# Feed-forward hidden transposes moved from the tensor engine to 32×32 block transposes on the vector engine, with the unit schedule around them shifted

A Trainium2 kernel in raw Bass, reviewed for correctness before it was run.

## The reference

~~~python
import math
import jax, jax.numpy as jnp
from jax import lax
import numpy as np
D_MODEL = 2048
BATCH = 1
SEQ = 256
DEPTH = 1
MIX_WIDTH = D_MODEL
GROUP_DIM = 128
CONV_WIDTH = MIX_WIDTH // 2
GM_WIDTH = MIX_WIDTH - CONV_WIDTH
CONV_GROUPS = CONV_WIDTH // GROUP_DIM
GM_HEADS = GM_WIDTH // GROUP_DIM
CONV_K = 3
CHUNK = 128
D_FF = 256 * math.ceil(8 * D_MODEL / 3 / 256)
N_MEM = 256
XA_HEADS = 4
XA_HEAD_DIM = D_MODEL // XA_HEADS
IN_COLS = 3 * CONV_WIDTH + 2 * GM_WIDTH
EPS = 1e-6
kernel_name = "hybrid_conv_gmlp_macaron_xattn"
def _rmsnorm(x, g):
    x32 = x.astype(jnp.float32)
    y = x32 * lax.rsqrt(jnp.mean(x32 * x32, axis=-1, keepdims=True) + EPS)
    return (y * g.astype(jnp.float32)).astype(x.dtype)
def _swiglu(x, w_in, w_out):
    gate, up = jnp.split(x @ w_in, 2, axis=-1)
    return (jax.nn.silu(gate) * up) @ w_out
def _causal_dwconv(z, conv_w, conv_b):
    s = z.shape[1]
    zp = jnp.pad(z, ((0, 0), (CONV_K - 1, 0), (0, 0)))
    y = conv_b + conv_w[CONV_K - 1] * z
    for k in range(CONV_K - 1):
        y = y + conv_w[k] * zp[:, k:k + s]
    return y
def _spatial_gating(u, v, g_v, w_s, b_s):
    b, s, _ = v.shape
    vh = v.reshape(b, s // CHUNK, CHUNK, GM_HEADS, GROUP_DIM)
    vh = _rmsnorm(vh, g_v.reshape(GM_HEADS, GROUP_DIM))
    mask = jnp.tril(jnp.ones((CHUNK, CHUNK), dtype=bool))
    w = jnp.where(mask[None], w_s, jnp.zeros_like(w_s)).astype(vh.dtype)
    sg = jnp.einsum('hts,bnshc->bnthc', w, vh) + b_s.T[None, None, :, :, None].astype(vh.dtype)
    return u * sg.reshape(b, s, GM_WIDTH)
def _cross_attention(n, mem_n, w_q, w_k, w_v, w_o):
    b, s, _ = n.shape
    m = mem_n.shape[1]
    q = (n @ w_q).reshape(b, s, XA_HEADS, XA_HEAD_DIM)
    k = (mem_n @ w_k).reshape(b, m, XA_HEADS, XA_HEAD_DIM)
    v = (mem_n @ w_v).reshape(b, m, XA_HEADS, XA_HEAD_DIM)
    scores = jnp.einsum('bshd,bmhd->bhsm', q, k).astype(jnp.float32) * (XA_HEAD_DIM ** -0.5)
    p = jax.nn.softmax(scores, axis=-1).astype(q.dtype)
    o = jnp.einsum('bhsm,bmhd->bshd', p, v).reshape(b, s, XA_HEADS * XA_HEAD_DIM)
    return o @ w_o
def setup_inputs(seed: int = 0) -> dict:
    key = jax.random.key(seed)
    ks = jax.random.split(key, 32)
    f32 = jnp.float32
    def w(k, shape, fan_in):
        return jax.random.normal(k, shape, f32) * (fan_in ** -0.5)
    def gain(k, shape):
        return 1.0 + 0.1 * jax.random.normal(k, shape, f32)
    L = DEPTH
    return {
        "x": jax.random.normal(ks[0], (BATCH, SEQ, D_MODEL), f32),
        "mem": jax.random.normal(ks[1], (BATCH, N_MEM, D_MODEL), f32),
        "g_ffn1": gain(ks[2], (L, D_MODEL)),
        "w_ffn1_in": w(ks[3], (L, D_MODEL, 2 * D_FF), D_MODEL),
        "w_ffn1_out": w(ks[4], (L, D_FF, D_MODEL), D_FF),
        "g_mix": gain(ks[5], (L, D_MODEL)),
        "w_mix_in": w(ks[6], (L, D_MODEL, IN_COLS), D_MODEL),
        "conv_w": w(ks[7], (L, CONV_K, CONV_WIDTH), CONV_K),
        "conv_b": 0.01 * jax.random.normal(ks[8], (L, CONV_WIDTH), f32),
        "g_gm_v": gain(ks[9], (L, GM_WIDTH)),
        "w_spatial": w(ks[10], (L, GM_HEADS, CHUNK, CHUNK), CHUNK),
        "b_spatial": 1.0 + 0.1 * jax.random.normal(ks[11], (L, GM_HEADS, CHUNK), f32),
        "w_mix_out": w(ks[12], (L, MIX_WIDTH, D_MODEL), MIX_WIDTH),
        "g_xattn": gain(ks[13], (L, D_MODEL)),
        "g_mem": gain(ks[14], (L, D_MODEL)),
        "w_xq": w(ks[15], (L, D_MODEL, D_MODEL), D_MODEL),
        "w_xk": w(ks[16], (L, D_MODEL, D_MODEL), D_MODEL),
        "w_xv": w(ks[17], (L, D_MODEL, D_MODEL), D_MODEL),
        "w_xo": w(ks[18], (L, D_MODEL, D_MODEL), D_MODEL),
        "g_ffn2": gain(ks[19], (L, D_MODEL)),
        "w_ffn2_in": w(ks[20], (L, D_MODEL, 2 * D_FF), D_MODEL),
        "w_ffn2_out": w(ks[21], (L, D_FF, D_MODEL), D_FF),
        "g_final": gain(ks[22], (D_MODEL,)),
    }
def reference(x, mem, g_ffn1, w_ffn1_in, w_ffn1_out, g_mix, w_mix_in, conv_w, conv_b,
              g_gm_v, w_spatial, b_spatial, w_mix_out, g_xattn, g_mem, w_xq, w_xk, w_xv,
              w_xo, g_ffn2, w_ffn2_in, w_ffn2_out, g_final):
    h = x
    splits = [CONV_WIDTH, 2 * CONV_WIDTH, 3 * CONV_WIDTH, 3 * CONV_WIDTH + GM_WIDTH]
    for l in range(DEPTH):
        h = h + 0.5 * _swiglu(_rmsnorm(h, g_ffn1[l]), w_ffn1_in[l], w_ffn1_out[l])
        z = _rmsnorm(h, g_mix[l]) @ w_mix_in[l]
        gate_b, gate_c, h_c, u, v = jnp.split(z, splits, axis=-1)
        y_conv = gate_b * _causal_dwconv(gate_c * h_c, conv_w[l], conv_b[l])
        y_gm = _spatial_gating(u, v, g_gm_v[l], w_spatial[l], b_spatial[l])
        h = h + jnp.concatenate([y_conv, y_gm], axis=-1) @ w_mix_out[l]
        h = h + _cross_attention(_rmsnorm(h, g_xattn[l]), _rmsnorm(mem, g_mem[l]),
                                 w_xq[l], w_xk[l], w_xv[l], w_xo[l])
        h = h + 0.5 * _swiglu(_rmsnorm(h, g_ffn2[l]), w_ffn2_in[l], w_ffn2_out[l])
    return _rmsnorm(h, g_final)
_drawn_inputs = setup_inputs
def setup_inputs(seed=0):
    import zlib
    import numpy as np
    out = dict(_drawn_inputs(seed))
    spreads = {}
    factors = {'conv_b': 8.0, 'g_xattn': 8.0, 'g_mem': 5.592, 'g_ffn2': 7.575}
    for name, (base, spread) in spreads.items():
        noise = np.random.default_rng([zlib.crc32(name.encode()), seed]).standard_normal(out[name].shape)
        drawn = base * np.exp(spread * noise) if base else spread * noise
        out[name] = __import__('jax').numpy.asarray(drawn.astype(out[name].dtype))
    for name, factor in factors.items():
        out[name] = (out[name] * factor).astype(out[name].dtype)
    return out
~~~

## The kernel before

This version passed the check below.

Parts that the change does not touch are left out, as marked.

~~~python
from contextlib import ExitStack
import concourse.bass as bass
from concourse import mybir
ALU = mybir.AluOpType
ACT = mybir.ActivationFunctionType
AX_X = mybir.AxisListType.X
F32 = mybir.dt.float32
F32R = mybir.dt.float32r
P = 128
TOK = 2
SEQ = TOK * P
BLK = 512
GW = 2 * BLK
SETW = 4 * BLK
RAW = 4
RING = 4
EPS = 1e-6
XA_HEADS = 4
def starts(steps):
    at, n = {}, 0
    for name, k in steps:
        at[name] = n
        n += k
    return at
def build(nc, x, mem, g_ffn1, w_ffn1_in, w_ffn1_out, g_mix, w_mix_in, conv_w, conv_b, g_gm_v, w_spatial, b_spatial,
          w_mix_out, g_xattn, g_mem, w_xq, w_xk, w_xv, w_xo, g_ffn2, w_ffn2_in, w_ffn2_out, g_final, out):
    D = x.shape[2]
    KD = D // P
    FF = w_ffn1_out.shape[1]
    KF = FF // P
    FG = FF // BLK
    HEADS = w_spatial.shape[1]
    HALF = GW // P
    HD = D // XA_HEADS
    DT = HD // P
    SCALE = float(HD) ** -0.5
    assert KD % RING == 0 and KF % RING == 0 and FG % 2 == 1 and D == 2 * GW and HEADS == HALF
    groups = [(f"ffn1_in{g}", KD) for g in range(FG)] + [("ffn1_out0", KF), ("ffn1_out1", KF)]
    groups += [(n, KD) for n in ("C", "H", "B", "V", "U", "mix_out0", "mix_out1", "q0", "q1", "k0", "k1", "v0", "v1",
                                 "xo0", "xo1")]
    groups += [(f"ffn2_in{g}", KD) for g in range(FG)] + [("ffn2_out0", KF), ("ffn2_out1", KF)]
    UNIT0 = starts(groups)
    UNITS = dict(groups)
    SET = {name: i % 2 for i, (name, _) in enumerate(groups)}
    def done(group):
# ... lines 46 to 48 left out
    TURN = starts([("x0", 4), ("x1", 4)] + f1 + [("ffn1_out0", 4), ("ffn1_out1", 4), ("ws", 2), ("H", 4), ("B", 4),
                  ("U", 4), ("mix_out0", 4), ("memA", 4), ("mix_out1", 4), ("memB", 4), ("q0", 4), ("q1", 4),
                  ("k0", 4), ("p0", 2), ("k1", 4), ("p1", 2), ("xo0", 4), ("xo1", 4)] + f2)
    HI = starts([("x0", 4), ("x1", 4)] + f1 + [("ffn1_out0", 4), ("ffn1_out1", 4), ("U", 4), ("mix_out0", 4),
                ("memA", 4), ("mix_out1", 4), ("memB", 4), ("q0", 4), ("q1", 4), ("k0", 4), ("p0", 2), ("k1", 4),
                ("p1", 2), ("pv0", 4), ("pv1", 4), ("xo0", 4), ("xo1", 4)] + f2)
    TAKEN = starts([("x0", 4), ("x1", 4)] + f1 + [("ffn1_out0", 4), ("ffn1_out1", 4), ("ws", 2), ("U", 4),
                   ("mix_out0", 4), ("memA", 4), ("mix_out1", 4), ("memB", 4), ("q0", 4), ("q1", 4), ("k0", 4),
                   ("p0", 2), ("k1", 4), ("p1", 2), ("pv0", 4), ("pv1", 4), ("xo0", 4), ("xo1", 4)] + f2)
    STAGED = starts([(f"ffn1_in{g}", 2) for g in range(FG)] + [(n, 2) for n in (
        "ffn1_out0", "ffn1_out1", "H", "B", "U", "mix_out0", "mix_out1", "q0", "q1", "k0", "k1", "xo0", "xo1")]
        + [(f"ffn2_in{g}", 2) for g in range(FG)] + [("ffn2_out0", 2), ("ffn2_out1", 2)])
    SQUARED = starts([(n, 2) for n in ("x0", "x1", "ffn1_out0", "ffn1_out1", "mix_out0", "mix_out1", "mem0", "mem1",
                                       "xo0", "xo1", "ffn2_out0", "ffn2_out1")])
    NORM = starts([(n, 1) for n in ("x", "ffn1", "v", "mix", "mem", "xo", "final0", "final1")])
    BASE = (nc.sbuf_base + 31) // 32 * 32
    KB = 1024
# ... lines 66 to 74 left out
    h = put("h", [P, TOK, D], F32)
    xT_hi = put("xT_hi", [P, KD, SEQ], F32R)
    xT_lo = put("xT_lo", [P, KD, SEQ], F32R)
    raw = put("raw", [P, RAW, GW], F32)
    w_hi = put("w_hi", [P, RING, GW], F32R)
    w_lo = put("w_lo", [P, RING, GW], F32R)
    stage = put("stage", [P, TOK, GW], F32)
    scratch = put("scratch", [P, GW], F32)
    ident = put("ident", [P, P], F32)
# ... lines 84 to 97 left out
    ws = put("ws", [P, HEADS, P], F32, at=extra + 4 * KB)
    pT_hi = put("pT_hi", [P, XA_HEADS * 2, SEQ], F32R, at=extra)
    g_fin = put("g_fin", [P, D], F32, at=extra)
    big = extra + 8 * KB
# ... lines 102 to 123 left out
    ROW = starts([(n, k) for n, _, k in vectors])
    NROWS = sum(k for _, _, k in vectors)
    def col(name, k):
        return cols[:, ROW[name] + k:ROW[name] + k + 1]
    with ExitStack() as ctx:
        def sem(name):
            return ctx.enter_context(nc.semaphore(name))
        ps = ctx.enter_context(nc.psum_tensor("ps", [P, 2 * SETW], F32))
# ... lines 132 to 189 left out
        def _(sp):
            def load_units(src, unit0, n):
                for k in range(n):
                    dst = raw[:, k % RAW, :]
                    if len(src(k).shape) == 3:
                        dst = dst.rearrange("p (s n) -> p s n", s=2)
                    if not (isinstance(unit0, int) and unit0 + k < RAW):
                        sp.wait_ge(lo_ready, unit0 + (k - RAW + 1))
                    sp.dma_start(dst, src(k)).then_inc(raw_loaded[k % RAW], 16)
            def load_ffn_in(f, w):
                u0 = UNIT0[f"ffn{f}_in0"]
                load_units(ffn_in_src(w, 0), u0, KD)
                with sp.Fori(0, FG // 2) as i:
                    for j in range(2):
                        load_units(ffn_in_src(w, i * GW + (1 + j) * BLK), i * (2 * KD) + (u0 + (1 + j) * KD), KD)
            def load_pair(name, w, n):
                for c in range(2):
                    load_units(cols_src(w, c * GW), UNIT0[f"{name}{c}"], n)
            xv = x[0].rearrange("(t p) n -> p t n", p=P)
            for c in range(D // BLK):
                sp.dma_start(h[:, :, c * BLK:(c + 1) * BLK], xv[:, :, c * BLK:(c + 1) * BLK]).then_inc(x_loaded[c], 16)
            load_ffn_in(1, w_ffn1_in)
            load_pair("ffn1_out", w_ffn1_out, KF)
            for name, c in (("C", 1), ("H", 2), ("B", 0), ("V", 4), ("U", 3)):
                load_units(cols_src(w_mix_in, c * GW), UNIT0[name], KD)
# ... lines 215 to 223 left out
            load_ffn_in(2, w_ffn2_in)
            load_pair("ffn2_out", w_ffn2_out, KF)
            ov = out[0].rearrange("(t p) n -> p t n", p=P)
            for t in range(TOK):
# ... lines 228 to 241 left out
        def _(act):
            def hi_units(unit0, k0, k1):
                for k in range(k0, k1):
                    act.wait_ge(raw_loaded[k % RAW], unit0 * (16 // RAW) + 16 * (k // RAW + 1))
                    if not (isinstance(unit0, int) and unit0 + k < RING):
                        act.wait_ge(unit_used, unit0 + (k - RING + 1))
                    nc.scalar.activation(w_hi[:, k % RING, :], raw[:, k % RAW, :], ACT.Copy).then_inc(hi_ready, 1)
            def hi_scaled(dst, k0, g, s, name, b0=0, b1=4):
                for b in range(b0, b1):
                    act.wait_ge(turned, TURN[name] + b + 1)
                    for j in range(2):
                        k = 2 * b + j
                        ins = nc.scalar.activation(dst[:, k0 + k, :], bank(s, k * SEQ, SEQ), ACT.Copy, scale=col(g, k0 + k))
                    ins.then_inc(hi_taken, 1)
            def hi_plain(dst, k0, s, banks, ready, first, b0=0):
                for b in range(banks):
                    act.wait_ge(ready, first + b + 1)
                    nc.scalar.activation(dst[:, bass.ds(k0 + 2 * b, 2), :].rearrange("p k t -> p (k t)"),
                                         bank(s, (b0 + b) * BLK, BLK), ACT.Copy).then_inc(hi_taken, 1)
            def squares(src, c, name):
                for t in range(TOK):
                    if SQUARED[name] + t > 0:
                        act.wait_ge(squared, SQUARED[name] + t)
                    nc.scalar.activation(scratch[:, :], src[:, t, c * GW:(c + 1) * GW], ACT.Square,
                                         accum_out=ssq[:, c, t:t + 1]).then_inc(squared, 1)
            def root(norm, n):
                act.wait_ge(ms_ready, NORM[norm] + 1)
                nc.scalar.activation(small[:, 1, 0:n], small[:, 0, 0:n], ACT.Sqrt).then_inc(root_ready, 1)
            def silu(s, used):
                act.wait_ge(unit_used, used)
                for t in range(TOK):
                    nc.scalar.activation(scratch[:, t * BLK:(t + 1) * BLK], bank(s, t * GW, BLK), ACT.Silu,
                                         scale=rstd[:, t:t + 1]).then_inc(silu_ready, 1)
            def resid(name, c, dst, g, first, half):
                hi_units(first, 0, 4)
                act.wait_ge(staged, STAGED[name] + TOK)
                squares(h, c, name)
                hi_units(first, 4, 8)
                hi_scaled(dst, c * HALF, g, half, name)
            def ffn_in(f, norm):
                u0 = UNIT0[f"ffn{f}_in0"]
                act.wait_ge(rstd_ready, NORM[norm] + 1)
                with act.Fori(0, FG // 2) as i:
                    for j in range(2):
                        unit0 = i * (2 * KD) + (u0 + (1 + j) * KD)
                        hi_units(unit0, 0, 4)
                        silu(j, unit0)
                        hi_units(unit0, 4, 8)
                        hi_plain(hidT_hi, i * 8 + 4 * j, j, 2, turned, i * 4 + (TURN[f"ffn{f}_in0"] + 2 * j))
                        hi_units(unit0, 8, KD)
            def ffn_out(f):
                last = f"ffn{f}_in{FG - 1}"
                u0 = UNIT0[f"ffn{f}_out0"]
                hi_units(u0, 0, 4)
                silu(SET[last], u0)
                hi_units(u0, 4, 8)
                hi_plain(hidT_hi, 4 * (FG - 1), SET[last], 2, turned, TURN[last])
                hi_units(u0, 8, KF)
            def load_rows(name, v, k, landed):
                act.dma_start(rows[ROW[name]:ROW[name] + k, :], v.rearrange("(r c) -> r c", c=P)).then_inc(landed, 16)
            load_rows(*vectors[0], gain_loaded)
            act.wait_ge(cols_ready, 1)
            for b in range(4):
                hi_scaled(xT_hi, 0, "g_ffn1", 1, "x0", b, b + 1)
                hi_units(0, b, b + 1)
            for v in vectors[1:]:
                load_rows(*v, rows_loaded)
            act.dma_start(ws[:, :, :], w_spatial[0].rearrange("h t s -> t h s")).then_inc(ws_loaded, 16)
            act.dma_start(g_v[:, :], g_gm_v[0].partition_broadcast(P)).then_inc(gv_loaded, 16)
            for c in range(2):
                act.wait_ge(x_loaded[2 * c], 16)
                act.wait_ge(x_loaded[2 * c + 1], 16)
                squares(h, c, f"x{c}")
            hi_units(0, 4, 7)
            hi_scaled(xT_hi, HALF, "g_ffn1", 1, "x1")
            hi_units(0, 7, 8)
            root("x", TOK)
            hi_units(0, 8, KD)
            ffn_in(1, "x")
            ffn_out(1)
            u = UNIT0["ffn1_out1"]
            resid("ffn1_out0", 0, xT_hi, "g_mix", u, SET["ffn1_out0"])
            hi_units(u, 8, KF)
            u = UNIT0["C"]
            resid("ffn1_out1", 1, xT_hi, "g_mix", u, SET["ffn1_out1"])
            root("ffn1", TOK)
            hi_units(u, 8, KD)
            u = UNIT0["H"]
            hi_units(u, 0, 4)
            act.wait_ge(unit_used, done("C"))
            act.wait_ge(rstd_ready, NORM["ffn1"] + 1)
# ... lines 333 to 338 left out
            for b in range(4):
                act.wait_ge(turned, TURN["H"] + b + 1)
                nc.scalar.activation(zT[:, 2 * b:2 * b + 2, :].rearrange("p k t -> p (k t)"), bank(SET["H"], b * BLK, BLK),
                                     ACT.Copy)
                for k in (2 * b, 2 * b + 1):
                    nc.scalar.activation(convT[:, k, :], bank(SET["H"], k * SEQ, SEQ), ACT.Identity,
                                         scale=col("conv_w", 2 * HALF + k), bias=col("conv_b", k)).then_inc(z_taken, 1)
            hi_units(u, 8, KD)
# ... lines 347 to 357 left out
            act.wait_ge(act_step, TOK)
            act.wait_ge(staged, STAGED["H"] + TOK)
            nc.scalar.activation(c_buf[:, :, :], v_buf[:, :, :], ACT.Square).then_inc(v_squared, 1)
            hi_units(u, 4, 7)
            root("v", TOK * HEADS)
            hi_units(u, 7, 14)
            for hd in range(HEADS):
                if hd % 2 == 0:
                    act.wait_ge(gated, hd // 2 + 1)
                nc.scalar.activation(sg[:, :, hd * P:(hd + 1) * P],
                                     bank(SET["V"], hd * SEQ, SEQ).rearrange("p (t c) -> p t c", t=TOK), ACT.Identity,
                                     bias=col("b_spatial", hd)).then_inc(sg_ready, 1)
            hi_units(u, 14, KD)
            u = UNIT0["mix_out0"]
            hi_units(u, 0, 8)
            hi_plain(yT_hi, HALF, SET["U"], 4, turned, TURN["U"])
            hi_units(u, 8, KD)
            u = UNIT0["mix_out1"]
# ... lines 376 to 433 left out
            hi_units(u, 0, 4)
            act.wait_ge(staged, STAGED["ffn2_out0"] + TOK)
            squares(h, 0, "ffn2_out0")
            hi_units(u, 4, KF)
            for t in range(TOK):
                act.wait_ge(staged, STAGED["ffn2_out1"] + t + 1)
                act.wait_ge(squared, SQUARED["ffn2_out1"] + t)
                nc.scalar.activation(scratch[:, :], h[:, t, GW:D], ACT.Square, accum_out=ssq[:, 1, t:t + 1]).then_inc(squared, 1)
                root(f"final{t}", 1)
                act.wait_ge(gained, TOK + t + 1)
                act.wait_ge(rstd_ready, NORM[f"final{t}"] + 1)
                nc.scalar.activation(h[:, t, GW:D], stage[:, t, :], ACT.Copy, scale=rstd[:, t:t + 1]).then_inc(out_ready[1], 1)
        @block.vector
        def _(dve):
            steps = [0]
            def chain(ins):
                ins.then_inc(dve_step, 1)
                steps[0] += 1
                dve.wait_ge(dve_step, steps[0])
            def lo_units(unit0, k0, k1):
                for k in range(k0, k1):
                    dve.wait_ge(hi_ready, unit0 + (k + 1))
                    nc.vector.tensor_tensor(w_lo[:, k % RING, :], raw[:, k % RAW, :], w_hi[:, k % RING, :].bitcast(F32),
                                            ALU.subtract).then_inc(lo_ready, 1)
            def lo_scaled(dst, hi, k0, g, s, name, b0=0, b1=4):
                for b in range(b0, b1):
                    dve.wait_ge(hi_taken, HI[name] + b + 1)
                    for j in range(2):
                        k = 2 * b + j
                        ins = nc.vector.scalar_tensor_tensor(out=dst[:, k0 + k, :], in0=bank(s, k * SEQ, SEQ),
                                                             scalar=col(g, k0 + k), in1=hi[:, k0 + k, :].bitcast(F32),
                                                             op0=ALU.mult, op1=ALU.subtract)
                    ins.then_inc(taken, 1)
            def lo_plain(dst, hi, k0, s, banks, first, b0=0):
                for b in range(banks):
                    dve.wait_ge(hi_taken, first + b + 1)
                    nc.vector.tensor_tensor(dst[:, bass.ds(k0 + 2 * b, 2), :].rearrange("p k t -> p (k t)"),
                                            bank(s, (b0 + b) * BLK, BLK),
                                            hi[:, bass.ds(k0 + 2 * b, 2), :].rearrange("p k t -> p (k t)").bitcast(F32),
                                            ALU.subtract).then_inc(taken, 1)
            def norm(name, total, count, res):
                ms, rt, inv, t = (small[:, i, 0:res.shape[1]] for i in range(4))
                if isinstance(total, tuple):
                    chain(nc.vector.tensor_tensor(t, total[0], total[1], ALU.add))
                    total = t
                nc.vector.tensor_scalar(ms, total, 1.0 / count, EPS, ALU.mult, ALU.add).then_inc(ms_ready, 1)
                dve.wait_ge(root_ready, NORM[name] + 1)
                chain(nc.vector.reciprocal(inv, rt))
                chain(nc.vector.tensor_tensor(t, inv, inv, ALU.mult))
                chain(nc.vector.tensor_tensor(t, t, ms, ALU.mult))
                chain(nc.vector.tensor_scalar(t, t, -0.5, 1.5, ALU.mult, ALU.add))
                nc.vector.tensor_tensor(res, inv, t, ALU.mult).then_inc(rstd_ready, 1)
                dve.wait_ge(rstd_ready, NORM[name] + 1)
            def add_resid(name, c, coef):
                dve.wait_ge(unit_used, done(name))
                for t in range(TOK):
                    hs = h[:, t, c * GW:(c + 1) * GW]
                    nc.vector.scalar_tensor_tensor(out=hs, in0=bank(SET[name], t * GW, GW), scalar=coef, in1=hs,
                                                   op0=ALU.mult, op1=ALU.add).then_inc(staged, 1)
            def resid(name, c, coef, g, first):
                lo_units(first, 0, 4)
                add_resid(name, c, coef)
                lo_units(first, 4, 8)
                lo_scaled(xT_lo, xT_hi, c * HALF, g, SET[name], name)
            def gate(s, silus):
                for t in range(TOK):
                    dve.wait_ge(silu_ready, silus + t + 1)
                    nc.vector.scalar_tensor_tensor(out=stage[:, t, 0:BLK], in0=bank(s, t * GW + BLK, BLK),
                                                   scalar=rstd[:, t:t + 1], in1=scratch[:, t * BLK:(t + 1) * BLK],
                                                   op0=ALU.mult, op1=ALU.mult).then_inc(staged, 1)
            def ffn_in(f):
                u0 = UNIT0[f"ffn{f}_in0"]
                s0 = (f - 1) * 2 * FG
                with dve.Fori(0, FG // 2) as i:
                    for j in range(2):
                        unit0 = i * (2 * KD) + (u0 + (1 + j) * KD)
                        lo_units(unit0, 0, 4)
                        gate(j, i * 4 + (s0 + 2 * j))
                        lo_units(unit0, 4, 8)
                        lo_plain(hidT_lo, hidT_hi, i * 8 + 4 * j, j, 2, i * 4 + (HI[f"ffn{f}_in0"] + 2 * j))
                        lo_units(unit0, 8, KD)
            def ffn_out(f):
                last = f"ffn{f}_in{FG - 1}"
                u0 = UNIT0[f"ffn{f}_out0"]
                lo_units(u0, 0, 4)
                gate(SET[last], (f - 1) * 2 * FG + 2 * (FG - 1))
                lo_units(u0, 4, 8)
                lo_plain(hidT_lo, hidT_hi, 4 * (FG - 1), SET[last], 2, HI[last])
                lo_units(u0, 8, KF)
            def scaled(name, scale):
                dve.wait_ge(unit_used, done(name))
                for t in range(TOK):
                    nc.vector.tensor_scalar(stage[:, t, :], bank(SET[name], t * GW, GW), scale[:, t:t + 1], None,
                                            ALU.mult).then_inc(staged, 1)
            halves = (ssq[:, 0, :], ssq[:, 1, :])
            dve.wait_ge(rows_turned, 1)
            nc.vector.tensor_copy(cols[:, 0:KD], bank(0, 0, KD)).then_inc(cols_ready, 1)
            dve.wait_ge(cols_ready, 1)
            for b in range(4):
                lo_scaled(xT_lo, xT_hi, 0, "g_ffn1", 1, "x0", b, b + 1)
                lo_units(0, b, b + 1)
            lo_units(0, 4, 7)
            lo_scaled(xT_lo, xT_hi, HALF, "g_ffn1", 1, "x1")
            lo_units(0, 7, 8)
            dve.wait_ge(squared, SQUARED["x1"] + 2)
            norm("x", halves, D, rstd[:, :])
            lo_units(0, 8, 13)
            dve.wait_ge(rows_turned, 2)
            nc.vector.tensor_copy(cols[:, KD:NROWS], bank(1, KD, NROWS - KD)).then_inc(cols_ready, 1)
            dve.wait_ge(cols_ready, 2)
            lo_units(0, 13, KD)
            ffn_in(1)
            ffn_out(1)
            u = UNIT0["ffn1_out1"]
            resid("ffn1_out0", 0, 0.5, "g_mix", u)
            lo_units(u, 8, KF)
            u = UNIT0["C"]
            resid("ffn1_out1", 1, 0.5, "g_mix", u)
            dve.wait_ge(squared, SQUARED["ffn1_out1"] + 2)
            norm("ffn1", halves, D, rstd[:, :])
            lo_units(u, 8, 13)
            for b in range(2):
                dve.wait_ge(turned, TURN["ws"] + b + 1)
                nc.vector.tensor_copy(wsT[:, 4 * b:4 * b + 4, :].rearrange("s h t -> s (h t)"),
                                      bank(SET["ffn1_out1"], b * BLK, BLK)).then_inc(taken, 1)
            lo_units(u, 13, KD)
            lo_units(UNIT0["H"], 0, KD)
# ... lines 561 to 563 left out
            for t in range(TOK):
                dve.wait_ge(c_taken, t + 1)
                nc.vector.scalar_tensor_tensor(out=stage[:, t, :], in0=bank(SET["H"], t * GW, GW), scalar=rstd[:, t:t + 1],
                                               in1=c_buf[:, t, :], op0=ALU.mult, op1=ALU.mult).then_inc(staged, 1)
            lo_units(u, 4, 12)
            dve.wait_ge(z_taken, HALF)
            for shift in (1, 2):
                for k in range(HALF):
                    y = convT[:, k, shift:SEQ]
                    ins = nc.vector.scalar_tensor_tensor(out=y, in0=zT[:, k, 0:SEQ - shift],
                                                         scalar=col("conv_w", (2 - shift) * HALF + k), in1=y,
                                                         op0=ALU.mult, op1=ALU.add)
                    ins.then_inc(conv_done, 1)
                dve.wait_ge(conv_done, HALF * shift)
            lo_units(u, 12, KD)
# ... lines 579 to 582 left out
            cv = convT[:, :, :].rearrange("p k t -> p (k t)")
            dve.wait_ge(turned, TURN["B"] + 4)
            nc.vector.tensor_tensor(cv, cv, bank(SET["B"], 0, SETW), ALU.mult).then_inc(yc_product, 1)
            lo_units(u, 8, 10)
# ... lines 587 to 607 left out
            for t in range(TOK):
                nc.vector.scalar_tensor_tensor(out=stage[:, t, :], in0=bank(SET["U"], t * GW, GW), scalar=rstd[:, t:t + 1],
                                               in1=sg[:, t, :], op0=ALU.mult, op1=ALU.mult).then_inc(staged, 1)
            lo_units(u, 4, 8)
            lo_plain(yT_lo, yT_hi, HALF, SET["U"], 4, HI["U"])
# ... lines 613 to 624 left out
            lo_units(u, 13, KD)
            def turned_qk(name, scale, dst, hi, k0, u):
                lo_units(u, 0, 4)
                scaled(name, scale)
# ... lines 629 to 683 left out
            for t in range(TOK):
                nc.vector.tensor_tensor(h[:, t, 0:GW], h[:, t, 0:GW], g_fin[:, 0:GW], ALU.mult).then_inc(gained, 1)
            lo_units(u, 8, KF)
            for t in range(TOK):
                if t == 0:
# ... lines 689 to 691 left out
                nc.vector.scalar_tensor_tensor(out=h[:, t, GW:D], in0=bank(SET["ffn2_out1"], t * GW, GW), scalar=0.5,
                                               in1=h[:, t, GW:D], op0=ALU.mult, op1=ALU.add).then_inc(staged, 1)
                dve.wait_ge(staged, STAGED["ffn2_out1"] + t + 1)
                nc.vector.tensor_tensor(stage[:, t, :], h[:, t, GW:D], g_fin[:, GW:D], ALU.mult).then_inc(gained, 1)
                dve.wait_ge(squared, SQUARED["ffn2_out1"] + t + 1)
                norm(f"final{t}", (ssq[:, 0, t:t + 1], ssq[:, 1, t:t + 1]), D, rstd[:, t:t + 1])
# ... lines 698 to 700 left out
        def _(pe):
            def mul_units(unit0, n, k0, k1, T_hi, T_lo, s, tiles=tuple(range(TOK))):
                for k in range(k0, k1):
                    pe.wait_ge(lo_ready, unit0 + (k + 1))
                    for t in tiles:
                        for xs, ws_ in ((T_hi, w_hi), (T_hi, w_lo), (T_lo, w_hi)):
                            for b in range(2):
                                ins = nc.tensor.matmul(bank(s, t * GW + b * BLK, BLK), xs[:, k, t * P:(t + 1) * P],
                                                       ws_[:, k % RING, b * BLK:(b + 1) * BLK],
                                                       start=(k == 0 and xs is T_hi and ws_ is w_hi),
                                                       stop=(k == n - 1 and xs is T_lo))
                    if TOK - 1 in tiles:
                        ins.then_inc(unit_used, 1)
                    elif k == n - 1:
                        ins.then_inc(last_tile, 1)
            def turn(src, s, k1, k0=0):
                for k in range(k0, k1):
                    for t in range(TOK):
                        ins = nc.tensor.transpose(bank(s, k * SEQ + t * P, P), src(k, t), ident[:, :])
                    if k % 2 == 1:
                        ins.then_inc(turned, 1)
            def from_stage(k, t):
                return stage[:, t, k * P:(k + 1) * P]
            def from_half(a, c):
                return lambda k, t: a[:, t, c * GW + k * P:c * GW + (k + 1) * P]
            def group(name, T_hi, T_lo, k0, k1, **tiles):
                mul_units(UNIT0[name], UNITS[name], k0, k1, T_hi, T_lo, SET[name], **tiles)
            def mul_split(out, lhs, rhs, first, last):
                for n, (a, b) in enumerate(((0, 0), (0, 1), (1, 0))):
                    ins = nc.tensor.matmul(out, lhs[a], rhs[b], start=first and n == 0, stop=last and n == 2)
                return ins
            def ffn_in(f):
                u0 = UNIT0[f"ffn{f}_in0"]
                with pe.Fori(0, FG // 2) as i:
                    for j in range(2):
                        unit0 = i * (2 * KD) + (u0 + (1 + j) * KD)
                        s = (1 + j) % 2
                        if j == 0:
                            pe.wait_ge(taken, i * 4 + TAKEN[f"ffn{f}_in0"])
                        else:
                            pe.wait_ge(taken, i * 4 + (TAKEN[f"ffn{f}_in0"] + 2))
                        mul_units(unit0, KD, 0, 4, xT_hi, xT_lo, s)
                        pe.wait_ge(staged, i * 4 + (STAGED[f"ffn{f}_in0"] + 2 * j + 2))
                        turn(from_stage, j, 4)
                        mul_units(unit0, KD, 4, KD, xT_hi, xT_lo, s)
            def ffn_out(f):
                last = f"ffn{f}_in{FG - 1}"
                a, b = f"ffn{f}_out0", f"ffn{f}_out1"
                pe.wait_ge(taken, TAKEN[last])
                group(a, hidT_hi, hidT_lo, 0, 4)
                pe.wait_ge(staged, STAGED[last] + TOK)
                turn(from_stage, SET[last], 4)
                group(a, hidT_hi, hidT_lo, 4, KF - 4)
                pe.wait_ge(taken, TAKEN[last] + 2)
                group(a, hidT_hi, hidT_lo, KF - 4, KF)
                group(b, hidT_hi, hidT_lo, 0, 4)
                pe.wait_ge(staged, STAGED[a] + TOK)
                if f == 1:
                    turn(from_half(h, 0), SET[a], HALF)
                    group(b, hidT_hi, hidT_lo, 4, KF)
                else:
                    group(b, hidT_hi, hidT_lo, 4, KF - RING)
                    for t in range(TOK):
                        group(b, hidT_hi, hidT_lo, KF - RING, KF, tiles=(t,))
            def resid(name, c, first, T_hi, T_lo, before):
                pe.wait_ge(taken, before)
                group(first, T_hi, T_lo, 0, 4)
                pe.wait_ge(staged, STAGED[name] + TOK)
                turn(from_half(h, c), SET[name], HALF)
                group(first, T_hi, T_lo, 4, 8)
            pe.wait_ge(ident_ready, 1)
            pe.wait_ge(gain_loaded, 16)
            nc.tensor.transpose(bank(0, 0, KD), rows[0:KD, :], ident[0:KD, 0:KD]).then_inc(rows_turned, 1)
            for q in range(2):
                pe.wait_ge(x_loaded[q], 16)
                turn(from_half(h, 0), 1, 4 * q + 4, 4 * q)
            pe.wait_ge(cols_ready, 1)
            for b in range(2):
                pe.wait_ge(taken, TAKEN["x0"] + b + 1)
                group("ffn1_in0", xT_hi, xT_lo, 2 * b, 2 * b + 2)
            pe.wait_ge(taken, TAKEN["x0"] + 4)
            for q in range(2):
                pe.wait_ge(x_loaded[2 + q], 16)
                turn(from_half(h, 1), 1, 4 * q + 4, 4 * q)
            group("ffn1_in0", xT_hi, xT_lo, 4, 8)
            pe.wait_ge(taken, TAKEN["x1"] + 4)
            group("ffn1_in0", xT_hi, xT_lo, 8, 9)
            pe.wait_ge(rows_loaded, 16 * (len(vectors) - 1))
            nc.tensor.transpose(bank(1, 0, NROWS), rows[0:NROWS, :], ident[0:NROWS, 0:NROWS]).then_inc(rows_turned, 1)
            group("ffn1_in0", xT_hi, xT_lo, 9, KD)
            pe.wait_ge(cols_ready, 2)
            ffn_in(1)
            ffn_out(1)
            resid("ffn1_out1", 1, "C", xT_hi, xT_lo, TAKEN["ffn1_out0"] + 4)
            pe.wait_ge(taken, TAKEN["ffn1_out1"] + 4)
            group("C", xT_hi, xT_lo, 8, 9)
            pe.wait_ge(ws_masked, 1)
            for hd in range(HEADS):
                ins = nc.tensor.transpose(bank(SET["ffn1_out1"], hd * P, P), ws[:, hd, :], ident[:, :])
                if hd % 4 == 3:
                    ins.then_inc(turned, 1)
            group("C", xT_hi, xT_lo, 9, KD)
            pe.wait_ge(taken, TAKEN["ws"] + 2)
            group("H", xT_hi, xT_lo, 0, KD)
            pe.wait_ge(c_taken, TOK)
            group("B", xT_hi, xT_lo, 0, 4)
            pe.wait_ge(staged, STAGED["H"] + TOK)
            turn(from_stage, SET["H"], HALF)
            group("B", xT_hi, xT_lo, 4, KD)
            pe.wait_ge(z_taken, HALF)
            group("V", xT_hi, xT_lo, 0, 4)
            pe.wait_ge(staged, STAGED["B"] + TOK)
            turn(from_stage, SET["B"], HALF)
            group("V", xT_hi, xT_lo, 4, KD)
            pe.wait_ge(yc_product, 1)
            group("U", xT_hi, xT_lo, 0, 10)
            pe.wait_ge(vn_ready, TOK)
            for hd in range(HEADS):
                ins = nc.tensor.matmul(bank(SET["V"], hd * SEQ, SEQ), wsT[:, hd, :], v_buf[:, :, hd * P:(hd + 1) * P],
                                       start=True, stop=True)
                if hd % 2 == 1:
                    ins.then_inc(gated, 1)
            group("U", xT_hi, xT_lo, 10, KD)
            pe.wait_ge(sg_ready, HEADS)
            pe.wait_ge(yc_ready, 1)
            group("mix_out0", yT_hi, yT_lo, 0, 4)
            pe.wait_ge(staged, STAGED["U"] + TOK)
            turn(from_stage, SET["U"], HALF)
            group("mix_out0", yT_hi, yT_lo, 4, 8)
            pe.wait_ge(taken, TAKEN["U"] + 4)
# ... lines 831 to 834 left out
            pe.wait_ge(mem_loaded, 16)
            turn(from_half(mem_nat, 0), SET["mix_out0"], HALF)
            group("mix_out1", yT_hi, yT_lo, 9, KD)
            resid("mix_out1", 1, "q0", xT_hi, xT_lo, TAKEN["memA"] + 4)
            pe.wait_ge(taken, TAKEN["mix_out1"] + 4)
            group("q0", xT_hi, xT_lo, 8, 9)
            turn(from_half(mem_nat, 1), SET["mix_out1"], HALF)
            group("q0", xT_hi, xT_lo, 9, KD)
            def turned_group(name, T_hi, T_lo, before, running, k1):
                pe.wait_ge(taken, before)
                group(running, T_hi, T_lo, 0, 4)
                pe.wait_ge(staged, STAGED[name] + TOK)
                turn(from_stage, SET[name], HALF)
                group(running, T_hi, T_lo, 4, k1)
            def scores(pair):
                pe.wait_ge(taken, TAKEN[f"k{pair}"] + 4)
                for j in range(4):
                    for d in range(DT):
                        k = pair * HALF + (j // 2) * DT + d
                        tok = slice((j % 2) * P, (j % 2 + 1) * P)
                        ins = mul_split(bank(SET[f"k{pair}"], j * SEQ, SEQ), (qT_hi[:, k, tok], qT_lo[:, k, tok]),
                                        (kT_hi[:, k, :], kT_lo[:, k, :]), d == 0, d == DT - 1)
                ins.then_inc(scored, 1)
            def turn_probs(pair):
                pe.wait_ge(probs_ready, pair + 1)
                for hd in range(2):
                    for m in range(2):
                        for t in range(TOK):
                            at = (hd * 2 + t) * SEQ + m * P
                            ins = nc.tensor.transpose(bank(SET[f"k{pair}"], GW + (hd * 2 + m) * SEQ + t * P, P),
                                                      scratch[:, at:at + P], ident[:, :])
                    ins.then_inc(turned, 1)
            def attend(pair):
                pe.wait_ge(v_split, TOK * (pair + 1))
                pe.wait_ge(taken, TAKEN[f"p{pair}"] + 2)
                for d in range(2 * DT):
# ... lines 871 to 875 left out
                    if d % 2 == 1:
                        ins.then_inc(pv_done, 1)
            turned_group("q0", xT_hi, xT_lo, TAKEN["memB"] + 4, "q1", KD)
            turned_group("q1", memT_hi, memT_lo, TAKEN["q0"] + 4, "k0", KD)
# ... lines 880 to 904 left out
_INS = ["x", "mem", "g_ffn1", "w_ffn1_in", "w_ffn1_out", "g_mix", "w_mix_in", "conv_w", "conv_b", "g_gm_v", "w_spatial",
        "b_spatial", "w_mix_out", "g_xattn", "g_mem", "w_xq", "w_xk", "w_xv", "w_xo", "g_ffn2", "w_ffn2_in",
        "w_ffn2_out", "g_final"]
def kernel(**inputs):
# ... lines 909 to 913 left out
    for name in _INS:
        a = np.ascontiguousarray(inputs[name])
        arrays[f"in_{name}"] = a
        args.append(nc.dram_tensor(f"in_{name}", a.shape, mybir.dt.from_np(a.dtype), kind="ExternalInput").ap())
    shape = arrays["in_x"].shape
    args.append(nc.dram_tensor("out_0", shape, F32, kind="ExternalOutput").ap())
# ... lines 920 to 923 left out
~~~

## The change

The tensor engine is the busy engine in the two feed-forward blocks, so the transposes of the gated hidden tile are taken off it. The vector engine now turns `stage` into the same two PSUM banks with 32×32 block transposes: sixteen instructions per group, issued as four quadrants with one weight unit's low-part split between them. The scalar engine's `hi_plain` and the vector engine's `lo_plain` move from after unit 8 to after unit 11, so that the turned data is ready when they reach it. The tensor engine then runs its matmul units without a break.

~~~diff
--- before.py
+++ after.py
@@ -8,8 +8,9 @@
 F32R = mybir.dt.float32r
 P = 128
 TOK = 2
 SEQ = TOK * P
+Q = 32
 BLK = 512
 GW = 2 * BLK
 SETW = 4 * BLK
 RAW = 4
@@ -285,19 +286,19 @@
                     for j in range(2):
                         unit0 = i * (2 * KD) + (u0 + (1 + j) * KD)
                         hi_units(unit0, 0, 4)
                         silu(j, unit0)
-                        hi_units(unit0, 4, 8)
+                        hi_units(unit0, 4, 11)
                         hi_plain(hidT_hi, i * 8 + 4 * j, j, 2, turned, i * 4 + (TURN[f"ffn{f}_in0"] + 2 * j))
-                        hi_units(unit0, 8, KD)
+                        hi_units(unit0, 11, KD)
             def ffn_out(f):
                 last = f"ffn{f}_in{FG - 1}"
                 u0 = UNIT0[f"ffn{f}_out0"]
                 hi_units(u0, 0, 4)
                 silu(SET[last], u0)
-                hi_units(u0, 4, 8)
+                hi_units(u0, 4, 11)
                 hi_plain(hidT_hi, 4 * (FG - 1), SET[last], 2, turned, TURN[last])
-                hi_units(u0, 8, KF)
+                hi_units(u0, 11, KF)
             def load_rows(name, v, k, landed):
                 act.dma_start(rows[ROW[name]:ROW[name] + k, :], v.rearrange("(r c) -> r c", c=P)).then_inc(landed, 16)
             load_rows(*vectors[0], gain_loaded)
             act.wait_ge(cols_ready, 1)
@@ -494,8 +495,16 @@
                 lo_units(first, 0, 4)
                 add_resid(name, c, coef)
                 lo_units(first, 4, 8)
                 lo_scaled(xT_lo, xT_hi, c * HALF, g, SET[name], name)
+            def turn_quadrant(q, s, tiles):
+                for j in range(P // Q):
+                    dst = bank(s, 0, tiles * SEQ).rearrange("p (k t b) -> p t k b", t=TOK, b=P)
+                    src = stage[:, :, 0:tiles * P].rearrange("p t (k c) -> p t k c", c=P)
+                    ins = nc.vector.transpose(dst[j * Q:(j + 1) * Q, :, :, q * Q:(q + 1) * Q],
+                                              src[q * Q:(q + 1) * Q, :, :, j * Q:(j + 1) * Q])
+                if q == P // Q - 1:
+                    ins.then_inc(turned, tiles // 2)
             def gate(s, silus):
                 for t in range(TOK):
                     dve.wait_ge(silu_ready, silus + t + 1)
                     nc.vector.scalar_tensor_tensor(out=stage[:, t, 0:BLK], in0=bank(s, t * GW + BLK, BLK),
@@ -508,19 +517,29 @@
                     for j in range(2):
                         unit0 = i * (2 * KD) + (u0 + (1 + j) * KD)
                         lo_units(unit0, 0, 4)
                         gate(j, i * 4 + (s0 + 2 * j))
-                        lo_units(unit0, 4, 8)
+                        lo_units(unit0, 4, 5)
+                        dve.wait_ge(staged, i * 4 + (STAGED[f"ffn{f}_in0"] + 2 * j + TOK))
+                        for q in range(P // Q):
+                            turn_quadrant(q, j, BLK // P)
+                            lo_units(unit0, 5 + q, 6 + q)
+                        lo_units(unit0, 9, 11)
                         lo_plain(hidT_lo, hidT_hi, i * 8 + 4 * j, j, 2, i * 4 + (HI[f"ffn{f}_in0"] + 2 * j))
-                        lo_units(unit0, 8, KD)
+                        lo_units(unit0, 11, KD)
             def ffn_out(f):
                 last = f"ffn{f}_in{FG - 1}"
                 u0 = UNIT0[f"ffn{f}_out0"]
                 lo_units(u0, 0, 4)
                 gate(SET[last], (f - 1) * 2 * FG + 2 * (FG - 1))
-                lo_units(u0, 4, 8)
+                lo_units(u0, 4, 5)
+                dve.wait_ge(staged, STAGED[last] + TOK)
+                for q in range(P // Q):
+                    turn_quadrant(q, SET[last], BLK // P)
+                    lo_units(u0, 5 + q, 6 + q)
+                lo_units(u0, 9, 11)
                 lo_plain(hidT_lo, hidT_hi, 4 * (FG - 1), SET[last], 2, HI[last])
-                lo_units(u0, 8, KF)
+                lo_units(u0, 11, KF)
             def scaled(name, scale):
                 dve.wait_ge(unit_used, done(name))
                 for t in range(TOK):
                     nc.vector.tensor_scalar(stage[:, t, :], bank(SET[name], t * GW, GW), scale[:, t:t + 1], None,
@@ -738,20 +757,14 @@
                         if j == 0:
                             pe.wait_ge(taken, i * 4 + TAKEN[f"ffn{f}_in0"])
                         else:
                             pe.wait_ge(taken, i * 4 + (TAKEN[f"ffn{f}_in0"] + 2))
-                        mul_units(unit0, KD, 0, 4, xT_hi, xT_lo, s)
-                        pe.wait_ge(staged, i * 4 + (STAGED[f"ffn{f}_in0"] + 2 * j + 2))
-                        turn(from_stage, j, 4)
-                        mul_units(unit0, KD, 4, KD, xT_hi, xT_lo, s)
+                        mul_units(unit0, KD, 0, KD, xT_hi, xT_lo, s)
             def ffn_out(f):
                 last = f"ffn{f}_in{FG - 1}"
                 a, b = f"ffn{f}_out0", f"ffn{f}_out1"
                 pe.wait_ge(taken, TAKEN[last])
-                group(a, hidT_hi, hidT_lo, 0, 4)
-                pe.wait_ge(staged, STAGED[last] + TOK)
-                turn(from_stage, SET[last], 4)
-                group(a, hidT_hi, hidT_lo, 4, KF - 4)
+                group(a, hidT_hi, hidT_lo, 0, KF - 4)
                 pe.wait_ge(taken, TAKEN[last] + 2)
                 group(a, hidT_hi, hidT_lo, KF - 4, KF)
                 group(b, hidT_hi, hidT_lo, 0, 4)
                 pe.wait_ge(staged, STAGED[a] + TOK)
~~~

## The check

The check is the build for the chip, then a run in the instruction-level simulator with its race detector on. The run must end, and the outputs must be finite and agree with the reference within bounds. The ways it can end:

A. it passes
B. a data race: two accesses to the same memory (SBUF, PSUM or DRAM) that nothing orders, a PSUM bank conflict among them
C. a semaphore race: a wait that different increments can meet, or an increment or clear that is not ordered with a wait and can change what the wait sees
D. deadlock or hang: instructions wait on each other for ever, whether the build finds the cycle, the simulator stops, or the run times out
E. NaN or inf turns up in an output or on the way
F. wrong values: finite, but they differ from the reference by more than the check allows
G. a read of memory that was never written or still holds another tile's data, or an access out of bounds
H. the build refuses the kernel: no space, an operand or instruction that the hardware rules do not allow, or a check of the builder such as low-precision accumulation
I. the chip stops the program with an error

## The review, before the run

**Layout.** The old code put `stage[:, t, k*P:(k+1)*P]`, turned, at `bank(s, k*SEQ + t*P, P)`. The new destination view `"p (k t b) -> p t k b"` gives column k·256 + t·128 + b. The source view gives column k·128 + c for each t. Instruction (q, j) sends `src[32q+b, t, k, 32j+r]` to `dst[32j+r, t, k, 32q+b]`, which is the full transpose. Both operands have shape [32, 2, 4, 32] in the same order, and every innermost run is one 32-wide block. Over q and j all 128 partitions and all 1024 columns are written, so `hi_plain` reads nothing stale.

**`turned` counts.** Each group must add 2. Only q = 3, j = 3 signals, with `tiles // 2` = 2. The scalar engine waits for base+1 and base+2, and one increment meets both. Five trips of two groups plus the tail group cover all 11 (FF = 5632, FG = 11, KF = 44).

**`turned` now has two producers.**
- The tensor engine's `x1` increments reach the vector engine through `hi_taken` in `lo_scaled` before its first increment.
- Its next increments, for `ffn1_out0`, come after `pe.wait_ge(taken, TAKEN[last] + 2)`. That wait follows `lo_plain`, which follows `hi_taken`, which follows the scalar engine's last wait on `turned` for the block.
- Successive vector increments are separated by the `hi_taken` waits in `lo_plain`.

**PSUM banks.** The transposes write banks 0 and 1 of set j while the tensor engine fills the other set.
- Scalar `silu` reads banks 0 and 2; `gate` waits on `silu_ready` for both t.
- `gate` reads banks 1 and 3; `dve.wait_ge(staged, … + TOK)` completes both gates before the first transpose.
- The earlier matmuls are ordered through `unit_used` and then `silu_ready`.
- The tensor engine reuses set j only after the unchanged waits on `taken`, raised by `lo_plain`.
- During the transposes the scalar engine runs `hi_units`, which touch SBUF only.

**`stage` and `scratch`.**
- Gate writes to transpose reads are ordered by the same `staged` wait.
- Transpose reads to the next gate's writes are ordered by `turned`, scalar, `hi_taken`, vector.
- The next `silu` writes `scratch` after the scalar engine has waited on `turned`, which is now raised after the gate.

**Overlap among the transposes.** Different q write interleaved 32-column strips of the same partitions with no wait that orders them. They are disjoint by element. The passing version already had unordered interleaved strips, in the four loads of `h[:, :, c * BLK:(c + 1) * BLK]`, so a strided pattern is not by itself a conflict.

**Unit coverage.** Vector: 0–3, 4, then 5, 6, 7, 8 inside the quadrants, 9–10, 11 to the end. Scalar: 0–3, 4–10, 11 to the end. No unit is lost or repeated.

**Progress.** Scalar unit 10 needs 7 units of the group used, hence low parts 0–6. The vector engine produces these without waiting on `hi_plain`. Vector units 9–10 need the high parts that the scalar engine makes before `hi_plain`. The tail group's tensor wait comes before unit 40, well beyond 11. No cycle appears.

**Removed tensor waits on `staged`.** Later overwrites are guarded by `taken`, and `staged` is waited for again at `STAGED[a] + TOK`.

**Numerics and hardware.** A block transpose moves fp32 values and leaves the split unchanged. PSUM writes are 4-byte, which the Trainium skill's PSUM page requires of the vector engine. Each transpose has one SBUF input, so the two-input quadrant hazard does not arise.

**Least trusted place:** `ins.then_inc(turned, tiles // 2)`, together with the form of `nc.vector.transpose`. The Trainium skill's overview says that compute semaphores increment by 1, and every other compute increment in the visible code is 1. The skill's transpose tables list the vector path as ending in SBUF, while this one ends in PSUM with three free dimensions. The vector engine writes fp32 PSUM in general, and an increment by 2 does not break the protocol. The remaining danger is a refusal by the builder.

Chances: A 73%, B 5%, C 4%, D 3%, E 1%, F 3%, G 1%, H 9%, I 1%.

Forecast: A.

## The result

The version passed the check.

## Which parts matter

Each of these was run through the same check:

- the change without its part at lines 512 to 514 (from `lo_units(unit0, 4, 8)`) of the kernel before: deadlocked ("DeadlockException: Deadlock detected! / simulate(): machine quiescent with 29 timeline(s) still parked — deadlock: /   core 0 I-12925: parked on SemWait { wait: SyncWait { sync_type: semaphore, id: 96, ant_name: Some("barrier_Pool_Activation_PE_DVE_SP_gather"), wait_mode: sem_ge_imm, wait_value: Some(4), wait_reg: None }, receive_overhead_ns: 8 }")
- the change without its part at lines 742 to 753 (from `mul_units(unit0, KD, 0, 4, xT_hi, xT_lo, s)`) of the kernel before: failed with a data race ("PsumBankConflict: PSUM bank conflict (core 0): PE WRITE(ps) and the earlier DVE WRITE(ps) both use PSUM bank 0, partitions 0-31, and nothing orders them: the earlier instruction is DVE instruction #54 and engine PE is only synchronized with DVE instructions through #47. Two engines may not access one 2048-byte PSUM bank within the same 32-partition quadrant at the same time, reads included and whether or not their bytes overlap (here partitions 0-31 on DVE and 0-127 on PE): the bank is one single-ported RAM per partition and the hardware does not arbitra")

## Why

The transposes move from the tensor engine to the vector engine as one hand-off. The risky places are `turned`, PSUM banks 0 and 1 of the set being turned, `stage`, and the order of units around the hand-off.

**Both halves are needed.** Two runs decide this.
- With the vector part of `ffn_in` left out, nothing raises `turned` for the first looped group, because the tensor engine no longer transposes there.
  - The scalar engine reaches `hi_plain` after unit 10 and waits on `turned`.
  - The vector engine, past units 0–7, stands in `lo_plain` on `hi_taken`, which that `hi_plain` would raise.
  - The tensor engine waits at unit 8 for `lo_ready`, whose increment lies after `lo_plain`.
  - The run deadlocked. Its text names only a parked barrier wait; the chain is read from the code.
- With the tensor part left out, both engines transpose into the same set. The tensor engine's `staged` wait orders it after the gates, not after the vector transposes. The run reported a PE write and an earlier DVE write in PSUM bank 0 with nothing ordering them. The text does not say whether the PE write was a restored transpose or a matmul of a later group.

**Bank reuse.** After the change, the tensor engine's next writes to a turned set follow `pe.wait_ge(taken, …)`. For the group in set 0 of trip i, that is `i * 4 + (TAKEN[...] + 2)`, which both `lo_plain` increments of that group must meet. `lo_plain` follows `hi_taken`, which follows `turned`, which the last transpose raises. The tail group is guarded by `TAKEN[last] + 2` before unit 40, and the matmuls before it read only `hidT` rows 0 to 39.

**Counts.** Four tile columns of `nc.tensor.transpose` used to raise `turned` twice per group. Now one instruction adds `tiles // 2` = 2. With an increment of 1, the scalar wait for base+2 would never be met: the vector engine would stand in its second `lo_plain` step and could not reach the next group (not run).

**Gate before transpose.** The gates write `stage` and read banks 1 and 3; the transposes read `stage` and write banks 0 and 1. `dve.wait_ge(staged, i * 4 + (STAGED[...] + 2 * j + TOK))` waits for both gates. The Trainium skill's VectorE page says that program order alone does not make a same-engine read after a write safe, so dropping this line would leave the read of `stage` unordered (not run).

**Order of units.** The scalar engine makes units 0–10 before `hi_plain`, and the vector engine splits the same units before `lo_plain`, so neither needs the other's later work. The scalar engine could be put off as far as unit 14. Its unit 15 needs 12 units used, hence the low part of unit 11, which lies behind `lo_plain`. Placing `hi_plain` after all of `KD` would therefore deadlock (not run). Keeping 8 on the scalar side would not: `turned` rises before the vector engine asks for unit 8, so by the code that move affects timing only (not run).

**Layout.** Instruction (q, j) sends rows 32q.. and columns 32j.. of each tile to rows 32j.. and columns 32q... The loops cover all sixteen blocks, for both t and four k. Swapping the q and j offsets on one side would move each block to its own place turned only inside, giving finite wrong values (not run). The passing comparison confirms the indices.

**Not settled.** No run isolates the vector part of `ffn_out`, the scalar engine's shift to 11, or the `staged` wait. Whether the change is faster is not shown.

## On a chip

The pass leaves open whether a chip's vector engine performs this block transpose into PSUM with three free dimensions: the Trainium skill's VectorE page lists that transpose path as ending in SBUF, though its PSUM page allows 4-byte vector writes in general. It also leaves open the compute increment of 2, since the skill's overview says that compute semaphores increment by 1; nothing shown tries either on silicon.

## The review in hindsight

The forecast was right. The step that decided it was tracing bank reuse: "The tensor engine reuses set j only after the unchanged waits on `taken`, raised by `lo_plain`", together with the chain from `turned` through `hi_taken`. The run that kept the tensor transposes is consistent with this: it reported a tensor-engine write not ordered after a vector write, and by the code `staged` alone does not cover the vector transposes. The count of 2 per group was also right, and the doubt about the builder was closed by the pass.

One argument was weak. The interleaved strips of different q were excused by comparing them with the four DMA loads of `h`. That concerns DMAs into SBUF. The closer support is that these writes are all on one engine, go to disjoint columns, and are followed by one signalled last instruction, a form the passing version already used, without the interleaving, in `lo_scaled`. The progress check showed there was no cycle but did not work out how many units of slack `hi_plain` has.

## What to carry to other kernels

When work moves from one engine to another, check that the old producer is removed and the new one added in the same change: the runs gave a deadlock when nobody signalled and a PSUM bank conflict when both wrote. A wait that guarded the old producer's input, here the tensor engine's wait on `staged`, does not by itself order it against the new producer's output. Follow the bank from the new writer through each reader's semaphore to the next writer, and recount the signal that now comes from a different engine.
